# A change to a kernel

A Trainium2 kernel in Tile. Each change is traced through the code before it is run; then its result is given, and at the end why.

## The inputs

From the reference program:

~~~python
D_MODEL = 1024
BATCH = 1
SEQ = 512
DEPTH = 2
POOL_WIDTH = 256
POOL_GROUPS = 4
POOL_GROUP_DIM = POOL_WIDTH // POOL_GROUPS
POOL_WINDOWS = (2, 4, 8, 16)
ATTN_HEADS = 4
ATTN_QK_DIM = 64
ATTN_V_DIM = 2 * ATTN_QK_DIM
ATTN_QK_WIDTH = ATTN_HEADS * 2 * ATTN_QK_DIM
ATTN_WIDTH = ATTN_HEADS * ATTN_V_DIM
Q_BLOCK = 128
LRU_WIDTH = 256
LRU_BLOCKS = 4
LRU_BLOCK_DIM = LRU_WIDTH // LRU_BLOCKS
LRU_CONV_WIDTH = 4
LRU_C = 8.0
LRU_DIRECTIONS = 2
N_BRANCH = 3
D_FF = 2816
NORM_EPS = 1e-6
SUBLN_EPS = 1e-5
IN_SPLITS = (POOL_WIDTH, ATTN_QK_WIDTH, ATTN_QK_WIDTH, ATTN_WIDTH, LRU_WIDTH, LRU_WIDTH, N_BRANCH * D_MODEL)
IN_WIDTH = 256 + 512 + 512 + 512 + 256 + 256 + 3 * 1024
kernel_name = "hybrid_pool_diffattn_rglru_encoder"
_first_inputs = setup_inputs
_narrow_inputs = setup_inputs
~~~

The reference program's inputs, by name, type and shape:

~~~text
x: float32 [1, 512, 1024]
ffn1_norm: float32 [2, 1024]
ffn1_w_in: float32 [2, 1024, 5632]
ffn1_w_out: float32 [2, 2816, 1024]
mix_norm: float32 [2, 1024]
w_in: float32 [2, 1024, 5376]
pool_w: float32 [2, 4, 64, 64]
pool_scale: float32 [2, 256]
attn_lambda: float32 [2, 4, 64]
attn_subln: float32 [2, 128]
lru_conv_w: float32 [2, 4, 256]
lru_conv_b: float32 [2, 256]
lru_w_a: float32 [2, 2, 4, 64, 64]
lru_b_a: float32 [2, 2, 256]
lru_w_x: float32 [2, 2, 4, 64, 64]
lru_b_x: float32 [2, 2, 256]
lru_lambda: float32 [2, 2, 256]
w_branch_pool: float32 [2, 256, 1024]
w_branch_attn: float32 [2, 512, 1024]
w_branch_lru: float32 [2, 256, 1024]
merge_bias: float32 [2, 3, 1024]
w_out: float32 [2, 1024, 1024]
ffn2_norm: float32 [2, 1024]
ffn2_w_in: float32 [2, 1024, 5632]
ffn2_w_out: float32 [2, 2816, 1024]
final_norm: float32 [1024]
~~~

## The kernel

This version passes the check below.

~~~python
import math
from contextlib import ExitStack
import concourse.bass as bass
import concourse.tile as tile
from concourse import mybir
from concourse._compat import with_exitstack
F32 = mybir.dt.float32
F32R = mybir.dt.float32r
AF = mybir.ActivationFunctionType
ALU = mybir.AluOpType
ADD, SUB, MUL, MAX, MIN = ALU.add, ALU.subtract, ALU.mult, ALU.max, ALU.min
PSUM = bass.MemoryType.PSUM
DEPTH = 2
D = 1024
S = 512
KD = D // 128
DFF = 2816
KF = DFF // 128
NH = 4
EPS = 1e-6
SUB_EPS = 1e-5
WINDOWS = (2, 4, 8, 16)
LAM_INIT = [0.8 - 0.6 * math.exp(-0.3 * l) for l in range(DEPTH)]
SLOPES = [2.0 ** (-2.0 * (h + 1)) for h in range(NH)]
OFF_P, OFF_Q, OFF_K, OFF_V, OFF_LX, OFF_LG, OFF_G = 0, 256, 768, 1280, 1792, 2048, 2304
PCOLS = {}
NP = 0
for _name, _n in [
    ("g1", 8), ("gm", 8), ("g2", 8), ("mb", 24), ("ba", 4), ("bx", 4), ("lam", 4), ("ps", 2),
    ("sub", 1), ("cw", 8), ("cb", 2), ("lp", 4),
]:
    PCOLS[_name] = (NP, _n)
    NP += _n
NPAR = DEPTH * NP + 8
C_ID, C_ONE, C_DIST, C_EDGE, C_INVW, C_EPS = 0, 128, 256, 256 + 896, 256 + 896 + 32, 256 + 896 + 34
NCST = C_EPS + 2
SLOTS = 72
LOOK = 2
AHEAD = 2.0
class Block:
    def __init__(self, load):
        self.load = load
        self.raw = None
class Counted:
    def __init__(self, eng, fixed, rate):
        self.eng, self.fixed, self.rate, self.t = eng, fixed, rate, 0.0
    def __getattr__(self, name):
        fn = getattr(self.eng, name)
        def call(*args, **kw):
            o = kw["out"] if "out" in kw else args[0]
            n = 1
            for d in o.shape[1:]:
                n *= d
            rate = self.rate
            if name in ("tensor_copy", "tensor_scalar"):
                rate *= 0.5
            if name == "matmul" and kw["rhs"].dtype == F32:
                rate *= 4.0
            self.t += self.fixed + n * rate
            return fn(*args, **kw)
        return call
class Unit:
    def __init__(self, block, view, mm, after, nk=8, cost=5.2, shape=None):
        self.block = block
        self.view = view
        self.mm = mm
        self.after = after
        self.nk = nk
        self.cost = cost
        self.shape = shape or [8, 128]
        self.hi = self.lo = None
        self.late = 0
@with_exitstack
def trunk_kernel(ctx, tc, xT, pm, cst, bd, f1i, f1o, win, wbp, wba, wbl, wout, f2i, f2o, out):
    nc = tc.nc
    V, A, PE, SP = Counted(nc.vector, 0.075, 0.00104), Counted(nc.scalar, 0.14, 0.00083), Counted(nc.tensor, 0.0, 0.00042), nc.sync
    cp_ = ctx.enter_context(tc.tile_pool(name="const", bufs=1))
    sp = ctx.enter_context(tc.tile_pool(name="slots", bufs=SLOTS))
    rp = ctx.enter_context(tc.tile_pool(name="raw", bufs=3))
    wp = ctx.enter_context(tc.tile_pool(name="whl", bufs=3))
    dp = ctx.enter_context(tc.tile_pool(name="pad", bufs=2))
    mp = ctx.enter_context(tc.tile_pool(name="small", bufs=24))
    pp = ctx.enter_context(tc.tile_pool(name="psum", bufs=8, space=PSUM))
    def slot(dt=F32, name="s"):
        return sp.tile([128, S], dt, tag="s", name=name)
    def bank(name="ps"):
        return pp.tile([128, S], F32, tag="ps", name=name)
    def small(n=1):
        return mp.tile([128, 4], F32, tag="m", name="m")[:, 0:n]
    def f(t):
        return t.bitcast(F32)
    def hilo(src, name):
        hi, lo = slot(F32R, name + "h"), slot(F32R, name + "l")
        A.activation(out=hi, in_=src, func=AF.Copy)
        V.tensor_tensor(out=lo, in0=src, in1=f(hi), op=SUB)
        return hi, lo
    def mm3(acc, wh, wl, zh, zl, first, last):
        PE.matmul(acc, lhsT=wh, rhs=zh, start=first, stop=False)
        PE.matmul(acc, lhsT=wh, rhs=zl, start=False, stop=False)
        PE.matmul(acc, lhsT=wl, rhs=zh, start=False, stop=last)
    par = cp_.tile([128, NPAR], F32, tag="par", name="par")
    cs = cp_.tile([128, NCST], F32, tag="cst", name="cst")
    hmb = cp_.tile([128, DEPTH * 24], F32, tag="hmb", name="hmb")
    hab = cp_.tile([128, DEPTH * 8], F32, tag="hab", name="hab")
    sp4 = cp_.tile([128, DEPTH * 4], F32, tag="sp4", name="sp4")
    nlam = cp_.tile([128, DEPTH], F32, tag="nlam", name="nlam")
    subg = cp_.tile([128, DEPTH], F32, tag="subg", name="subg")
    ident = cs[:, C_ID:C_ID + 128]
    ones = cs[:, C_ONE:C_ONE + 128]
    def pc(l, name, i):
        o = l * NP + PCOLS[name][0] + i
        return par[:, o:o + 1]
    def pcs(l, name):
        o = l * NP + PCOLS[name][0]
        return par[:, o:o + PCOLS[name][1]]
    x = [None] * KD
    st = {}
    def z_chunk(m, gain):
        zh, zl = slot(F32R, "zh"), slot(F32R, "zl")
        A.activation(out=zh, in_=x[m], func=AF.Copy, scale=gain(m))
        V.scalar_tensor_tensor(out=zl, in0=x[m], scalar=gain(m), in1=f(zh), op0=MUL, op1=SUB)
        st["z"][m] = (zh, zl)
        sq_chunk(m)
    def sq_chunk(m):
        if m == 0:
            st["acc"] = slot(name="acc")
            A.activation(out=st["acc"], in_=x[m], func=AF.Square)
        else:
            q = slot(name="sq")
            A.activation(out=q, in_=x[m], func=AF.Square)
            V.tensor_tensor(out=st["acc"], in0=st["acc"], in1=q, op=ADD)
    def rsqrt_newton(y0, m):
        t, r = slot(name="nt"), slot(name="r")
        V.tensor_tensor(out=t, in0=y0, in1=y0, op=MUL)
        V.scalar_tensor_tensor(out=t, in0=t, scalar=-0.5, in1=m, op0=MUL, op1=MUL)
        V.scalar_tensor_tensor(out=r, in0=t, scalar=1.5, in1=y0, op0=ADD, op1=MUL)
        return r
    def inv_rms(acc, n, eps, col):
        ps = bank("nrm")
        PE.matmul(ps, lhsT=ones, rhs=acc, start=True, stop=True)
        y0, m = slot(name="y0"), slot(name="m")
        A.activation(out=y0, in_=ps, func=AF.Abs_reciprocal_sqrt, scale=1.0 / n, bias=cs[:, C_EPS + col:C_EPS + col + 1])
        V.tensor_scalar(out=m, in0=ps, scalar1=1.0 / n, scalar2=eps, op0=MUL, op1=ADD)
        return rsqrt_newton(y0, m)
    def norm_R():
        st["R"] = inv_rms(st.pop("acc"), D, EPS, 0)
    units = []
    hooks = {}
    def add_hook(i, fn):
        hooks.setdefault(i, []).append(fn)
    def blk(pieces):
        def load(raw):
            for dst, src in pieces:
                SP.dma_start(out=dst(raw), in_=src)
        return Block(load)
    def cols_block(w, c0, n=256):
        return blk([(
            lambda raw: raw[:, 0:8 * n].rearrange("p (k f) -> p k f", f=n),
            w[:, c0:c0 + n].rearrange("(k p) f -> p k f", p=128),
        )])
    def col_view(s, n=256, k=8, c=128):
        return lambda raw: raw[:, 0:k * n].rearrange("p (k f) -> p k f", f=n)[:, :, s * c:(s + 1) * c]
    def zmm(get_bank, nk=KD, src="z"):
        def mm(u, k0, k1):
            if k0 == 0:
                get_bank(True)
            acc = get_bank(False)
            for k in range(k0, k1):
                zh, zl = st[src][k]
                mm3(acc, u.hi[:, k * 128:(k + 1) * 128], u.lo[:, k * 128:(k + 1) * 128], zh, zl, k == 0, k == nk - 1)
        return mm
    def new_bank_fn(box):
        def g(make):
            if make:
                box["ps"] = bank()
            return box["ps"]
        return g
    def ffn(l, wi, wo, next_gain, last):
        h = [None] * KF
        def pair(j, bg, bu, s):
            box, bx2 = {}, {}
            def after_gate():
                g, th = slot(name="g"), slot(name="th")
                V.tensor_tensor(out=g, in0=box["ps"], in1=st["R"], op=MUL)
                A.activation(out=th, in_=g, func=AF.Tanh, scale=0.5)
                V.scalar_tensor_tensor(out=g, in0=th, scalar=1.0, in1=g, op0=ADD, op1=MUL)
                V.tensor_tensor(out=g, in0=g, in1=st["R"], op=MUL)
                box["g"] = g
            def after_up():
                g = box["g"]
                V.tensor_tensor(out=g, in0=bx2["ps"], in1=g, op=MUL)
                h[j] = hilo(g, "h")
            units.append(Unit(bg, col_view(s), zmm(new_bank_fn(box)), after_gate))
            units.append(Unit(bu, col_view(s), zmm(new_bank_fn(bx2)), after_up))
        for jj in range(KF // 2):
            bg, bu = cols_block(wi, jj * 256), cols_block(wi, DFF + jj * 256)
            pair(2 * jj, bg, bu, 0)
            pair(2 * jj + 1, bg, bu, 1)
        kbs = [(0, 8), (8, 15), (15, KF)]
        for cg in range(4):
            blocks = []
            for k0, k1 in kbs:
                blocks.append(blk([(
                    lambda raw, n=k1 - k0: raw[:, 0:n * 256].rearrange("p (k f) -> p k f", f=256),
                    wo[k0 * 128:k1 * 128, cg * 256:(cg + 1) * 256].rearrange("(k p) f -> p k f", p=128),
                )]))
            boxes = [{}, {}]
            order = [(b, s) for b in range(3) for s in range(2)] if cg < 3 else [(b, s) for s in range(2) for b in range(3)]
            for b, s in order:
                k0, k1 = kbs[b]
                def mm(u, a0, a1, k0=k0, k1=k1, box=boxes[s]):
                    if k0 == 0:
                        box["ps"] = bank()
                    for k in range(k0, k1):
                        o = (k - k0) * 128
                        mm3(box["ps"], u.hi[:, o:o + 128], u.lo[:, o:o + 128], h[k][0], h[k][1], k == 0, k == KF - 1)
                def after(m=2 * cg + s, box=boxes[s], fin=b == 2):
                    if not fin:
                        return
                    if m == 0:
                        st["z"] = [None] * KD
                    V.scalar_tensor_tensor(out=x[m], in0=box["ps"], scalar=0.25, in1=x[m], op0=MUL, op1=ADD)
                    if last:
                        sq_chunk(m)
                    else:
                        z_chunk(m, next_gain)
                n = k1 - k0
                units.append(Unit(blocks[b], col_view(s, 256, n), mm, after, nk=n, cost=0.65 * n, shape=[n, 128]))
    def mixer(l, side):
        g = {}
        proj = lambda off, n=256: cols_block(win[l], off, n)
        def tile128(block, s, after):
            box = {}
            units.append(Unit(block, col_view(s), zmm(new_bank_fn(box)), lambda: after(box["ps"])))
        lx, xf = [None] * 2, [None] * 2
        lru = {}
        def after_lx(c):
            def fn(ps):
                lx[c] = slot(name="lx")
                V.tensor_tensor(out=lx[c], in0=ps, in1=st["R"], op=MUL)
                if c == 1:
                    side.add("lru", lru_steps())
            return fn
        def conv(c):
            t = slot(name="xf")
            A.activation(out=t, in_=lx[c], func=AF.Identity, scale=pc(l, "cw", 2 * 2 + c), bias=pc(l, "cb", c))
            for j, (o0, o1, i0) in ((0, (2, S, 0)), (1, (1, S, 0)), (3, (0, S - 1, 1))):
                V.scalar_tensor_tensor(
                    out=t[:, o0:o1], in0=lx[c][:, i0:i0 + o1 - o0], scalar=pc(l, "cw", 2 * j + c), in1=t[:, o0:o1], op0=MUL, op1=ADD)
            xf[c] = t
            lx[c] = None
        def lru_gate(d, c):
            e = d * 2 + c
            r, i = bank("r"), bank("i")
            PE.matmul(r, lhsT=g["bd"][:, e * 128:(e + 1) * 128], rhs=xf[c], start=True, stop=True)
            PE.matmul(i, lhsT=g["bd"][:, (4 + e) * 128:(5 + e) * 128], rhs=xf[c], start=True, stop=True)
            th, a, t, ix = slot(name="thr"), slot(name="a"), slot(name="tl"), slot(name="ix")
            A.activation(out=th, in_=r, func=AF.Tanh, scale=0.5, bias=hab[:, l * 8 + e:l * 8 + e + 1])
            A.activation(out=ix, in_=i, func=AF.Tanh, scale=0.5, bias=hab[:, l * 8 + 4 + e:l * 8 + 5 + e])
            sc = sp4[:, l * 4 + e:l * 4 + e + 1]
            A.activation(out=a, in_=th, func=AF.Exp, scale=sc, bias=sc)
            A.activation(out=t, in_=th, func=AF.Tanh, scale=sc, bias=sc)
            A.activation(out=th, in_=a, func=AF.Square)
            V.scalar_tensor_tensor(out=ix, in0=ix, scalar=1.0, in1=xf[c], op0=ADD, op1=MUL)
            V.scalar_tensor_tensor(out=t, in0=th, scalar=1.0, in1=t, op0=ADD, op1=MUL)
            V.tensor_scalar(out=t, in0=t, scalar1=-1.0, scalar2=1e-26, op0=MUL, op1=MAX)
            lru[d, c] = (a, t, ix)
        def lru_root():
            for key in [k for k in lru if k[0] != "h"]:
                a, m, ix = lru[key]
                y0 = slot(name="y0")
                A.activation(out=y0, in_=m, func=AF.Abs_reciprocal_sqrt)
                lru[key] = (a, m, ix, y0)
        def lru_scan(d, c):
            a, m, ix, y0 = lru.pop((d, c))
            V.tensor_tensor(out=m, in0=m, in1=y0, op=MUL)
            V.tensor_tensor(out=y0, in0=m, in1=y0, op=MUL)
            V.tensor_scalar(out=y0, in0=y0, scalar1=-0.25, scalar2=0.75, op0=MUL, op1=ADD)
            V.tensor_tensor(out=m, in0=m, in1=y0, op=MUL)
            V.tensor_tensor(out=m, in0=m, in1=ix, op=MUL)
            hh = slot(name="hs")
            if d == 0:
                V.tensor_tensor_scan(out=hh, data0=a, data1=m, initial=0.0, op0=MUL, op1=ADD)
            else:
                V.tensor_tensor_scan(out=hh[:, ::-1], data0=a[:, ::-1], data1=m[:, ::-1], initial=0.0, op0=MUL, op1=ADD)
            lru["h", d, c] = hh
        def lru_out(c):
            hs = lru.pop(("h", 0, c))
            V.tensor_tensor(out=hs, in0=hs, in1=lru.pop(("h", 1, c)), op=ADD)
            V.scalar_tensor_tensor(out=hs, in0=hs, scalar=0.5, in1=g.pop(("gelu", c)), op0=MUL, op1=MUL)
            g["lru", c] = hilo(hs, "lr")
        def lru_steps():
            yield 2.2, lambda: conv(0)
            yield 2.2, lambda: conv(1)
            for c in range(2):
                for d in range(2):
                    yield 1.8, lambda d=d, c=c: lru_gate(d, c)
                yield 0.1, lru_root
                for d in range(2):
                    yield 3.6, lambda d=d, c=c: lru_scan(d, c)
            while ("gelu", 1) not in g:
                yield None, None
            for c in range(2):
                yield 2.0, lambda c=c: lru_out(c)
        def after_lg(c):
            def fn(ps):
                t, q = slot(name="lg"), slot(name="lq")
                V.tensor_tensor(out=t, in0=ps, in1=st["R"], op=MUL)
                A.activation(out=q, in_=t, func=AF.Square)
                k = math.sqrt(2.0 / math.pi)
                V.tensor_scalar(out=q, in0=q, scalar1=0.044715 * k, scalar2=k, op0=MUL, op1=ADD)
                V.tensor_tensor(out=q, in0=q, in1=t, op=MUL)
                A.activation(out=q, in_=q, func=AF.Tanh)
                V.scalar_tensor_tensor(out=t, in0=q, scalar=1.0, in1=t, op0=ADD, op1=MUL)
                g["gelu", c] = t
            return fn
        pads = {}
        def after_p(c):
            def fn(ps):
                P = dp.tile([128, 544], F32, tag="pad", name="pad")
                V.memset(P[:, 0:16], 0.0)
                V.memset(P[:, 528:544], 0.0)
                V.tensor_tensor(out=P[:, 16:528], in0=ps, in1=st["R"], op=MUL)
                pads[c] = P
                if c == 0:
                    side.add("pool", pool_steps())
            return fn
        def pool_win(c):
            P = pads.pop(c)
            W, o = dp.tile([128, 544], F32, tag="pad", name="padw"), slot(name="pw")
            tt = lambda out_, i0, i1: V.tensor_tensor(out=out_, in0=i0, in1=i1, op=ADD)
            if c == 0:
                tt(o[0:64], P[0:64, 15:527], P[0:64, 16:528])
                tt(W[64:128, 0:543], P[64:128, 0:543], P[64:128, 1:544])
                tt(o[64:128], W[64:128, 14:526], W[64:128, 16:528])
            else:
                tt(W[:, 0:543], P[:, 0:543], P[:, 1:544])
                tt(W[:, 0:541], W[:, 0:541], W[:, 2:543])
                tt(o[0:64], W[0:64, 12:524], W[0:64, 16:528])
                tt(W[64:128, 0:537], W[64:128, 0:537], W[64:128, 4:541])
                tt(o[64:128], W[64:128, 8:520], W[64:128, 16:528])
            e0 = C_EDGE + c * 16
            for t0, k in ((0, 0), (S - 8, 8)):
                V.tensor_tensor(out=o[:, t0:t0 + 8], in0=o[:, t0:t0 + 8], in1=cs[:, e0 + k:e0 + k + 8], op=MUL)
            V.scalar_tensor_tensor(out=o, in0=o, scalar=cs[:, C_INVW + c:C_INVW + c + 1], in1=P[:, 16:528], op0=MUL, op1=SUB)
            g["pw", c] = o
        def pool_mm(c):
            ps = bank("pool")
            PE.matmul(ps, lhsT=g["bd"][:, (8 + c) * 128:(9 + c) * 128], rhs=g.pop(("pw", c)), start=True, stop=True)
            hi, lo = slot(F32R, "ph"), slot(F32R, "pl")
            A.activation(out=hi, in_=ps, func=AF.Copy, scale=pc(l, "ps", c))
            V.scalar_tensor_tensor(out=lo, in0=ps, scalar=pc(l, "ps", c), in1=f(hi), op0=MUL, op1=SUB)
            g["pool", c] = (hi, lo)
        def pool_steps():
            for c in range(2):
                while c not in pads:
                    yield None, None
                yield 3.5, lambda c=c: pool_win(c)
            for c in range(2):
                yield 0.7, lambda c=c: pool_mm(c)
        vt, qk = [None] * 4, {}
        def v_rows(box):
            ps = bank("rt")
            for t in range(4):
                PE.transpose(ps[:, t * 128:(t + 1) * 128], st["R"][:, t * 128:(t + 1) * 128], ident)
            rc = small(4)
            V.tensor_copy(out=rc, in_=ps.rearrange("p (t c) -> p t c", c=128)[:, :, 0:1].rearrange("p t c -> p (t c)"))
            box["rc"] = rc
        def v_units():
            box = {}
            for q in range(2):
                b = blk([(
                    lambda raw: raw.rearrange("p (k f) -> p k f", f=512),
                    win[l][q * 512:(q + 1) * 512, OFF_V:OFF_V + 512].rearrange("(k p) f -> p k f", p=128),
                )])
                for s in range(2):
                    def mm(u, a0, a1, kk=q * 4 + s * 2):
                        if kk == 0:
                            box["ps"] = [bank("v") for _ in range(4)]
                        for t in range(4):
                            for k in (kk, kk + 1):
                                zh, zl = st["z"][k]
                                o = (k - kk) * 512
                                wh, wl = u.hi[:, o:o + 512], u.lo[:, o:o + 512]
                                th, tl = zh[:, t * 128:(t + 1) * 128], zl[:, t * 128:(t + 1) * 128]
                                acc = box["ps"][t]
                                PE.matmul(acc, lhsT=th, rhs=wh, start=k == 0, stop=False)
                                PE.matmul(acc, lhsT=th, rhs=wl, start=False, stop=False)
                                PE.matmul(acc, lhsT=tl, rhs=wh, start=False, stop=k == KD - 1)
                    def after(q=q, s=s):
                        if (q, s) == (0, 0):
                            v_rows(box)
                        if (q, s) != (1, 1):
                            return
                        for t in range(4):
                            hi, lo = slot(F32R, "vh"), slot(F32R, "vl")
                            rc = box["rc"][:, t:t + 1]
                            A.activation(out=hi, in_=box["ps"][t], func=AF.Copy, scale=rc)
                            V.scalar_tensor_tensor(out=lo, in0=box["ps"][t], scalar=rc, in1=f(hi), op0=MUL, op1=SUB)
                            vt[t] = (hi, lo)
                    units.append(Unit(
                        b, lambda raw, s=s: raw.rearrange("p (k f) -> p k f", f=512)[:, 2 * s:2 * s + 2, :],
                        mm, after, shape=[2, 512]))
        def after_q(h):
            def fn(ps):
                t = slot(name="q")
                V.scalar_tensor_tensor(out=t, in0=ps, scalar=-0.125 / SLOPES[h], in1=st["R"], op0=MUL, op1=MUL)
                qa = [slot(F32R, "qa0"), slot(F32R, "qa1")]
                for m in range(2):
                    a, b = slice(64 * m, 64 * m + 64), slice(64 - 64 * m, 128 - 64 * m)
                    A.activation(out=qa[m][a], in_=t[a], func=AF.Copy)
                    V.tensor_tensor(out=qa[m][b], in0=t[a], in1=f(qa[m])[a], op=SUB)
                qk["q", h] = qa
            return fn
        def after_k(h):
            def fn(ps):
                t = slot(name="k")
                V.tensor_tensor(out=t, in0=ps, in1=st["R"], op=MUL)
                kh = [slot(F32R, "kh0"), slot(F32R, "kh1")]
                kl = slot(F32R, "kl")
                for m in range(2):
                    a, b = slice(64 * m, 64 * m + 64), slice(64 - 64 * m, 128 - 64 * m)
                    A.activation(out=kh[m][a], in_=t[a], func=AF.Copy)
                    V.tensor_tensor(out=kl[a], in0=t[a], in1=f(kh[m])[a], op=SUB)
                    A.activation(out=kh[m][b], in_=t[a], func=AF.Copy)
                qk["k", h] = (kh, kl)
                if h == 0:
                    side.add("sc", score_steps())
                    side.add("av", av_steps())
            return fn
        wts = {}
        progress = {"t": -1}
        def score(h, qb):
            qa, (kh, kl) = qk["q", h], qk["k", h]
            ss = small(4)
            e = []
            for m in range(2):
                r = slice(64 * m, 64 * m + 64)
                ps = bank("sc")
                qs = slice(qb * 128, qb * 128 + 128)
                PE.matmul(ps, lhsT=qa[m][:, qs], rhs=kh[m], start=True, stop=False)
                PE.matmul(ps, lhsT=qa[m][r, qs], rhs=kl[r], start=False, stop=True)
                t = slot(name="e")
                c0 = C_DIST + 384 - 128 * qb
                V.tensor_tensor_reduce(
                    out=t, in0=ps, in1=cs[:, c0:c0 + S], op0=ADD, op1=MIN, scale=SLOPES[h], scalar=3.0e38, accum_out=ss[:, m:m + 1])
                A.activation(out=t, in_=t, func=AF.Exp, scale=-1.0, bias=ss[:, m:m + 1], accum_out=ss[:, 2 + m:3 + m])
                e.append(t)
            rs = small(2)
            V.reciprocal(rs, ss[:, 2:4])
            V.tensor_tensor(out=rs[:, 1:2], in0=rs[:, 1:2], in1=nlam[:, l:l + 1], op=MUL)
            A.activation(out=e[0], in_=e[0], func=AF.Copy, scale=rs[:, 0:1])
            V.scalar_tensor_tensor(out=e[0], in0=e[1], scalar=rs[:, 1:2], in1=e[0], op0=MUL, op1=ADD)
            wts[h, qb] = e[0]
            if qb == 3:
                del qk["q", h], qk["k", h]
        def score_steps():
            for h in range(NH):
                for qb in range(4):
                    while ("q", h) not in qk or ("k", h) not in qk or (h > 0 and qb >= 2 and progress["t"] < h - 1):
                        yield None, None
                    yield 2.3, lambda h=h, qb=qb: score(h, qb)
        wT, av = {}, {}
        def transp(h, kb):
            ps = bank("wT")
            for qb in range(4):
                PE.transpose(ps[:, qb * 128:(qb + 1) * 128], wts[h, qb][:, kb * 128:(kb + 1) * 128], ident)
            hi, lo = slot(F32R, "wh"), slot(F32R, "wl")
            A.activation(out=hi, in_=ps, func=AF.Copy)
            V.tensor_tensor(out=lo, in0=ps, in1=f(hi), op=SUB)
            wT[h, kb] = (hi, lo)
            if kb == 3:
                for qb in range(4):
                    del wts[h, qb]
                progress["t"] = h
        def avmm(h, kb):
            if kb == 0:
                av[h] = bank("av")
            vh, vl = vt[kb]
            wh, wl = wT.pop((h, kb))
            es = slice(h * 128, h * 128 + 128)
            mm3(av[h], vh[:, es], vl[:, es], wh, wl, kb == 0, kb == 3)
        def subln_sq(h):
            o, q = slot(name="o"), slot(name="oq")
            V.tensor_copy(out=o, in_=av.pop(h))
            A.activation(out=q, in_=o, func=AF.Square)
            g["o", h] = (o, q)
        def subln(h):
            o, q = g.pop(("o", h))
            r = inv_rms(q, 128, SUB_EPS, 1)
            V.scalar_tensor_tensor(out=o, in0=o, scalar=subg[:, l:l + 1], in1=r, op0=MUL, op1=MUL)
            g["attn", h] = hilo(o, "at")
        def av_steps():
            for h in range(NH):
                while (h, 3) not in wts:
                    yield None, None
                yield 1.2, lambda h=h: (transp(h, 0), transp(h, 1))
                yield 1.2, lambda h=h: (transp(h, 2), transp(h, 3), avmm(h, 0), avmm(h, 1))
                yield 0.6, lambda h=h: (avmm(h, 2), avmm(h, 3), subln_sq(h))
                yield 3.6, lambda h=h: subln(h)
        def after_gate(b, c):
            def fn(ps):
                t = slot(name="gt")
                V.tensor_tensor(out=t, in0=ps, in1=st["R"], op=MUL)
                o = l * 24 + b * 8 + c
                A.activation(out=t, in_=t, func=AF.Tanh, scale=0.5, bias=hmb[:, o:o + 1])
                g["gate", b, c] = t
            return fn
        def gates(b, cpair):
            block = proj(OFF_G + b * D + cpair * 256)
            for s in range(2):
                tile128(block, s, after_gate(b, cpair * 2 + s))
        def y02(cpair):
            cs0 = slice(cpair * 256, cpair * 256 + 256)
            b = blk([
                (lambda raw: raw[:, 0:512].rearrange("p (k f) -> p k f", f=256), wbp[l][:, cs0].rearrange("(k p) f -> p k f", p=128)),
                (lambda raw: raw[:, 512:1024].rearrange("p (k f) -> p k f", f=256), wbl[l][:, cs0].rearrange("(k p) f -> p k f", p=128)),
            ])
            box = {}
            def mm(u, a0, a1):
                while not all((n, c) in g for n in ("pool", "lru") for c in range(2)):
                    assert side.run(True)
                for s in range(2):
                    for bi, n in enumerate(("pool", "lru")):
                        ps = box[s, bi] = bank("y")
                        for k in range(2):
                            o = (bi * 2 + k) * 256 + s * 128
                            mm3(ps, u.hi[:, o:o + 128], u.lo[:, o:o + 128], *g[n, k], k == 0, k == 1)
                if cpair == 3:
                    for n in ("pool", "lru"):
                        for c in range(2):
                            del g[n, c]
            def after():
                for s in range(2):
                    c = cpair * 2 + s
                    t0, t2 = g.pop(("gate", 0, c)), g.pop(("gate", 2, c))
                    V.scalar_tensor_tensor(out=t0, in0=t0, scalar=1.0, in1=box[s, 0], op0=ADD, op1=MUL)
                    V.scalar_tensor_tensor(out=t2, in0=t2, scalar=1.0, in1=box[s, 1], op0=ADD, op1=MUL)
                    V.tensor_tensor(out=t0, in0=t0, in1=t2, op=ADD)
                    g["part", c] = t0
            units.append(Unit(b, lambda raw: raw[:, 0:1024].rearrange("p (k f) -> p k f", f=256), mm, after, shape=[4, 256]))
        def y1(cpair):
            b = blk([(
                lambda raw: raw[:, 0:1024].rearrange("p (k f) -> p k f", f=256),
                wba[l][:, cpair * 256:cpair * 256 + 256].rearrange("(k p) f -> p k f", p=128),
            )])
            box = {}
            def mm(u, a0, a1):
                while not all(("attn", h) in g for h in range(NH)):
                    assert side.run(True)
                for s in range(2):
                    ps = box[s] = bank("y1")
                    for k in range(4):
                        o = k * 256 + s * 128
                        mm3(ps, u.hi[:, o:o + 128], u.lo[:, o:o + 128], *g["attn", k], k == 0, k == 3)
                if cpair == 3:
                    for k in range(4):
                        del g["attn", k]
            def after():
                if cpair == 0:
                    st["mg"] = [None] * KD
                for s in range(2):
                    c = cpair * 2 + s
                    t, p = g.pop(("gate", 1, c)), g.pop(("part", c))
                    V.scalar_tensor_tensor(out=t, in0=t, scalar=1.0, in1=box[s], op0=ADD, op1=MUL)
                    V.tensor_tensor(out=t, in0=t, in1=p, op=ADD)
                    st["mg"][c] = hilo(t, "mg")
            units.append(Unit(b, lambda raw: raw[:, 0:1024].rearrange("p (k f) -> p k f", f=256), mm, after, shape=[4, 256]))
        def load_bd():
            g["bd"] = cp_.tile([128, 1280], F32, tag="bd", name="bd")
            SP.dma_start(out=g["bd"], in_=bd[l])
        n0 = len(units)
        b = proj(OFF_LX)
        for c in range(2):
            tile128(b, c, after_lx(c))
        add_hook(n0, load_bd)
        v_units()
        def qkheads(h0):
            bq, bk = proj(OFF_Q + h0 * 128), proj(OFF_K + h0 * 128)
            for s in range(2):
                tile128(bq, s, after_q(h0 + s))
            for s in range(2):
                tile128(bk, s, after_k(h0 + s))
        qkheads(0)
        b = proj(OFF_P)
        for c in range(2):
            tile128(b, c, after_p(c))
        b = proj(OFF_LG)
        for c in range(2):
            tile128(b, c, after_lg(c))
        gates(0, 0)
        gates(2, 0)
        gates(1, 0)
        gates(0, 1)
        gates(2, 1)
        qkheads(2)
        y02(0)
        gates(1, 1)
        gates(0, 2)
        gates(2, 2)
        y02(1)
        gates(1, 2)
        gates(0, 3)
        gates(2, 3)
        y02(2)
        gates(1, 3)
        y02(3)
        for cpair in range(4):
            y1(cpair)
        for cg in range(4):
            b = cols_block(wout[l], cg * 256)
            for s in range(2):
                box = {}
                def after(m=2 * cg + s, box=box):
                    if m == 0:
                        st["z"] = [None] * KD
                    V.scalar_tensor_tensor(out=x[m], in0=box["ps"], scalar=0.5, in1=x[m], op0=MUL, op1=ADD)
                    z_chunk(m, lambda mm_: pc(l, "g2", mm_))
                units.append(Unit(b, col_view(s), zmm(new_bank_fn(box), src="mg"), after))
    class Side:
        def __init__(self):
            self.threads = []
        def add(self, name, gen):
            self.threads.append([name, gen, None])
        def run(self, force=False):
            did = False
            low = PE.t - 6.0
            V.t, A.t = max(V.t, low), max(A.t, low)
            for t in list(self.threads):
                if t[2] is None:
                    t[2] = next(t[1], "end")
                    if t[2] == "end":
                        self.threads.remove(t)
                        continue
                    if t[2][1] is None:
                        t[2] = None
                        continue
                cost, fn = t[2]
                if not force and max(V.t, A.t) + cost > PE.t + AHEAD:
                    continue
                fn()
                did = True
                t[2] = None
            return did
    side = Side()
    def prologue():
        SP.dma_start(out=par, in_=pm)
        for m in range(KD):
            x[m] = slot(name="x")
        for m in range(2):
            SP.dma_start(out=x[m], in_=xT[m * 128:(m + 1) * 128, :])
    def prologue2():
        for m in range(2, KD):
            SP.dma_start(out=x[m], in_=xT[m * 128:(m + 1) * 128, :])
        SP.dma_start(out=cs, in_=cst)
    def prologue3():
        st["z"] = [None] * KD
        for m in range(KD):
            z_chunk(m, lambda mm_: pc(0, "g1", mm_))
    def derived():
        for l in range(DEPTH):
            V.tensor_scalar(out=hmb[:, l * 24:l * 24 + 24], in0=pcs(l, "mb"), scalar1=0.5, scalar2=None, op0=MUL)
            V.tensor_scalar(out=hab[:, l * 8:l * 8 + 4], in0=pcs(l, "ba"), scalar1=0.5, scalar2=None, op0=MUL)
            V.tensor_scalar(out=hab[:, l * 8 + 4:l * 8 + 8], in0=pcs(l, "bx"), scalar1=0.5, scalar2=None, op0=MUL)
            V.tensor_scalar(out=subg[:, l:l + 1], in0=pcs(l, "sub"), scalar1=1.0 - LAM_INIT[l], scalar2=None, op0=MUL)
            lam = pcs(l, "lam")
            w, q, s, p = small(4), small(4), small(4), small(4)
            A.activation(out=w, in_=lam, func=AF.Abs)
            A.activation(out=w, in_=w, func=AF.Exp, scale=-1.0)
            V.tensor_scalar(out=q, in0=w, scalar1=2.0, scalar2=None, op0=ADD)
            V.reciprocal(q, q)
            V.tensor_tensor(out=s, in0=w, in1=q, op=MUL)
            V.tensor_tensor(out=q, in0=s, in1=s, op=MUL)
            V.memset(p, 1.0 / 19.0)
            for n in (17, 15, 13, 11, 9, 7, 5, 3, 1):
                V.tensor_tensor(out=p, in0=p, in1=q, op=MUL)
                V.tensor_scalar(out=p, in0=p, scalar1=1.0 / n, scalar2=None, op0=ADD)
            V.tensor_tensor(out=p, in0=p, in1=s, op=MUL)
            V.tensor_scalar(out=w, in0=lam, scalar1=-1.0, scalar2=0.0, op0=MUL, op1=MAX)
            V.scalar_tensor_tensor(out=w, in0=p, scalar=2.0, in1=w, op0=MUL, op1=ADD)
            V.tensor_scalar(out=sp4[:, l * 4:l * 4 + 4], in0=w, scalar1=-4.0, scalar2=None, op0=MUL)
            lp = pcs(l, "lp")
            pr = small(2)
            V.tensor_tensor(out=pr[:, 0:1], in0=lp[:, 0:1], in1=lp[:, 1:2], op=MUL)
            V.tensor_tensor(out=pr[:, 1:2], in0=lp[:, 2:3], in1=lp[:, 3:4], op=MUL)
            ps = bank("lam")
            PE.matmul(ps[:, 0:2], lhsT=ones, rhs=pr, start=True, stop=True)
            e = small(2)
            A.activation(out=e, in_=ps[:, 0:2], func=AF.Exp)
            V.tensor_tensor(out=nlam[:, l:l + 1], in0=e[:, 1:2], in1=e[:, 0:1], op=SUB)
            V.tensor_scalar(out=nlam[:, l:l + 1], in0=nlam[:, l:l + 1], scalar1=-LAM_INIT[l], scalar2=None, op0=ADD)
    starts = {}
    def phase(fn, late):
        n = len(units)
        fn()
        for u in units[n:n + 2]:
            u.late = late
        starts[n] = late
    for l in range(DEPTH):
        phase(lambda: ffn(l, f1i[l], f1o[l], lambda m, l=l: pc(l, "gm", m), False), 1)
        n = len(units)
        mixer(l, side)
        for u in units[n:n + 2]:
            u.late = 1
        starts[n] = 1
        nw = len(units) - 8
        for u in units[nw:nw + 2]:
            u.late = 2
        last = l == DEPTH - 1
        phase(lambda: ffn(l, f2i[l], f2o[l], None if last else (lambda m, l=l: pc(l + 1, "g1", m)), last), 1)
    blocks = []
    for u in units:
        if not blocks or all(b is not u.block for b in blocks[-4:]):
            blocks.append(u.block)
    last_use = {}
    for i, u in enumerate(units):
        last_use[id(u.block)] = i
    state = {"dma": 0, "split": 0, "held": 0}
    def loads():
        while state["dma"] < len(blocks) and state["held"] < 3:
            b = blocks[state["dma"]]
            b.raw = rp.tile([128, 2048], F32, tag="raw", name="raw")
            b.load(b.raw)
            state["dma"] += 1
            state["held"] += 1
    def split(i):
        u = units[i]
        a, c = u.shape
        n = a * c
        u.hi = wp.tile([128, 1024], F32R, tag="wh", name="wh")
        u.lo = wp.tile([128, 1024], F32R, tag="wl", name="wl")
        src = u.view(u.block.raw)
        hi = u.hi[:, 0:n].rearrange("p (k f) -> p k f", f=c)
        lo = u.lo[:, 0:n].rearrange("p (k f) -> p k f", f=c)
        A.activation(out=hi, in_=src, func=AF.Copy)
        V.tensor_tensor(out=lo, in0=src, in1=f(hi), op=SUB)
        if last_use[id(u.block)] == i:
            u.block.raw = None
            state["held"] -= 1
            loads()
    def splits_to(i):
        while state["split"] < len(units) and state["split"] <= i:
            split(state["split"])
            state["split"] += 1
    def finish(i):
        u = units[i]
        u.after()
        u.hi = u.lo = None
        for fn in hooks.get(i, []):
            fn()
    with tc.manual_schedule():
        prologue()
        loads()
        prologue2()
        prologue3()
        i = 0
        while i < len(units):
            u = units[i]
            if u.late:
                w = units[i + 1]
                splits_to(i + 2)
                u.mm(u, 0, u.nk - u.late)
                if i in starts:
                    norm_R()
                w.mm(w, 0, w.nk - w.late)
                u.mm(u, u.nk - u.late, u.nk)
                w.mm(w, w.nk - w.late, w.nk)
                splits_to(i + 3)
                finish(i)
                finish(i + 1)
                i += 2
                if i == 2:
                    derived()
            else:
                splits_to(i + LOOK)
                u.mm(u, 0, u.nk)
                finish(i)
                side.run()
                i += 1
        r = inv_rms(st.pop("acc"), D, EPS, 0)
        for m in range(KD):
            o = DEPTH * NP + m
            V.scalar_tensor_tensor(out=x[m], in0=x[m], scalar=par[:, o:o + 1], in1=r, op0=MUL, op1=MUL)
            SP.dma_start(out=out[m * 128:(m + 1) * 128, :], in_=x[m])
_OUTS = [((1024, 512), "float32")]
def _constants():
    import numpy as np
    c = np.zeros((128, NCST), np.float32)
    c[:, C_ID:C_ID + 128] = np.eye(128, dtype=np.float32)
    c[:, C_ONE:C_ONE + 128] = 1.0
    c[:, C_DIST:C_DIST + 896] = np.abs(np.arange(128)[:, None] - (np.arange(896)[None, :] - 384))
    t = np.arange(S)
    for gr, w in enumerate(WINDOWS):
        count = np.minimum(t + w - w // 2, S) - np.maximum(t - w // 2, 0)
        ratio = w / count
        rows = slice((gr % 2) * 64, (gr % 2) * 64 + 64)
        e = C_EDGE + (gr // 2) * 16
        c[rows, e:e + 8] = ratio[:8]
        c[rows, e + 8:e + 16] = ratio[S - 8:]
        c[rows, C_INVW + gr // 2] = 1.0 / w
    c[:, C_EPS] = EPS
    c[:, C_EPS + 1] = SUB_EPS
    return c
def _columns(a):
    import numpy as np
    return np.ascontiguousarray(np.asarray(a).reshape(-1, 128).T)
def kernel(**inputs):
    import numpy as np
    import concourse.bacc as _bacc
    import concourse.tile as _tile
    from concourse import mybir as _mybir
    from concourse.bass_utils import run_bass_kernel_spmd as _run
    i = {k: np.asarray(v) for k, v in inputs.items()}
    xT = np.ascontiguousarray(i["x"][0].T)
    pm = np.zeros((128, NPAR), np.float32)
    bd = np.zeros((DEPTH, 128, 10, 128), np.float32)
    for l in range(DEPTH):
        cols = {
            "g1": _columns(i["ffn1_norm"][l]), "gm": _columns(i["mix_norm"][l]), "g2": _columns(i["ffn2_norm"][l]),
            "mb": _columns(i["merge_bias"][l]), "ba": _columns(i["lru_b_a"][l]), "bx": _columns(i["lru_b_x"][l]),
            "lam": _columns(i["lru_lambda"][l]), "ps": _columns(i["pool_scale"][l]), "sub": _columns(i["attn_subln"][l]),
            "cw": _columns(i["lru_conv_w"][l]), "cb": _columns(i["lru_conv_b"][l]),
        }
        for name, a in cols.items():
            o = l * NP + PCOLS[name][0]
            pm[:, o:o + a.shape[1]] = a
        o = l * NP + PCOLS["lp"][0]
        pm[0:64, o:o + 4] = i["attn_lambda"][l].T
        for s in range(2):
            r = slice(64 * s, 64 * s + 64)
            for c in range(2):
                for d in range(2):
                    bd[l, r, d * 2 + c, r] = i["lru_w_a"][l, d, 2 * c + s]
                    bd[l, r, 4 + d * 2 + c, r] = i["lru_w_x"][l, d, 2 * c + s]
                bd[l, r, 8 + c, r] = i["pool_w"][l, 2 * c + s]
    pm[:, DEPTH * NP:] = _columns(i["final_norm"])
    given = {
        "xT": xT, "pm": pm, "cst": _constants(), "bd": bd.reshape(DEPTH, 128, 1280),
        "f1i": i["ffn1_w_in"], "f1o": i["ffn1_w_out"], "win": i["w_in"], "wbp": i["w_branch_pool"],
        "wba": i["w_branch_attn"], "wbl": i["w_branch_lru"], "wout": i["w_out"],
        "f2i": i["ffn2_w_in"], "f2o": i["ffn2_w_out"],
    }
    nc = _bacc.Bacc("TRN2", target_bir_lowering=False, num_devices=1)
    arrays, args = {}, []
    for name, a in given.items():
        a = np.ascontiguousarray(a)
        arrays[f"in_{name}_dram"] = a
        args.append(nc.dram_tensor(f"in_{name}_dram", a.shape, _mybir.dt.from_np(a.dtype), kind="ExternalInput").ap())
    for n, (shape, dtype) in enumerate(_OUTS):
        dt = _mybir.dt.from_np(np.dtype(dtype))
        args.append(nc.dram_tensor(f"out_{n}_dram", shape, dt, kind="ExternalOutput").ap())
    with _tile.TileContext(nc) as tc:
        trunk_kernel(tc, *args)
    r = _run(nc, [arrays], core_ids=[0])
    got = r.results[0]["out_0_dram"]
    return np.ascontiguousarray(got.T).reshape(1, 512, 1024)
~~~

## The check

Each version is built for the chip and then run in the instruction-level simulator with its race detector on. The run must end, and the outputs must be finite and agree with the reference within bounds. A version can fail by a data race, a semaphore race, a deadlock, NaN or inf, wrong values, a read of memory that it has not written, or a refusal by the build. The simulator fills memory that was never written with NaN and refuses most reads of bytes that still belong to an earlier tile. Tile gives a tile its slot at its first write; tiles of one tag take their slots in the order in which the code first writes them, while other ready work may be reordered; a deadlock over slots is found when the kernel is built.

## Change 1, to the kernel above

~~~diff
--- before.py
+++ after.py
@@ -26,17 +26,19 @@
 PCOLS = {}
 NP = 0
 for _name, _n in [
-    ("g1", 8), ("gm", 8), ("g2", 8), ("mb", 24), ("ba", 4), ("bx", 4), ("lam", 4), ("ps", 2),
+    ("g1", 8), ("gm", 8), ("g2", 8), ("mb", 24), ("bab", 8), ("ps", 2),
     ("sub", 1), ("cw", 8), ("cb", 2), ("lp", 4),
 ]:
     PCOLS[_name] = (NP, _n)
     NP += _n
-NPAR = DEPTH * NP + 8
+LAM0 = DEPTH * NP
+FIN0 = LAM0 + DEPTH * 4
+NPAR = FIN0 + 8
 C_ID, C_ONE, C_DIST, C_EDGE, C_INVW, C_EPS = 0, 128, 256, 256 + 896, 256 + 896 + 32, 256 + 896 + 34
 NCST = C_EPS + 2
 SLOTS = 72
 LOOK = 2
-AHEAD = 2.0
+AHEAD = 4.0
 class Block:
     def __init__(self, load):
         self.load = load
@@ -86,7 +88,7 @@
     def bank(name="ps"):
         return pp.tile([128, S], F32, tag="ps", name=name)
     def small(n=1):
-        return mp.tile([128, 4], F32, tag="m", name="m")[:, 0:n]
+        return mp.tile([128, 8], F32, tag="m", name="m")[:, 0:n]
     def f(t):
         return t.bitcast(F32)
     def hilo(src, name):
@@ -139,6 +141,7 @@
         ps = bank("nrm")
         PE.matmul(ps, lhsT=ones, rhs=acc, start=True, stop=True)
         y0, m = slot(name="y0"), slot(name="m")
+        A.t += 2.6
         A.activation(out=y0, in_=ps, func=AF.Abs_reciprocal_sqrt, scale=1.0 / n, bias=cs[:, C_EPS + col:C_EPS + col + 1])
         V.tensor_scalar(out=m, in0=ps, scalar1=1.0 / n, scalar2=eps, op0=MUL, op1=ADD)
         return rsqrt_newton(y0, m)
@@ -266,6 +269,7 @@
             V.tensor_scalar(out=t, in0=t, scalar1=-1.0, scalar2=1e-26, op0=MUL, op1=MAX)
             lru[d, c] = (a, t, ix)
         def lru_root():
+            A.t += 2.6
             for key in [k for k in lru if k[0] != "h"]:
                 a, m, ix = lru[key]
                 y0 = slot(name="y0")
@@ -322,7 +326,8 @@
                 V.memset(P[:, 528:544], 0.0)
                 V.tensor_tensor(out=P[:, 16:528], in0=ps, in1=st["R"], op=MUL)
                 pads[c] = P
-                if c == 0:
+                pool_win(c)
+                if c == 1:
                     side.add("pool", pool_steps())
             return fn
         def pool_win(c):
@@ -352,10 +357,6 @@
             V.scalar_tensor_tensor(out=lo, in0=ps, scalar=pc(l, "ps", c), in1=f(hi), op0=MUL, op1=SUB)
             g["pool", c] = (hi, lo)
         def pool_steps():
-            for c in range(2):
-                while c not in pads:
-                    yield None, None
-                yield 3.5, lambda c=c: pool_win(c)
             for c in range(2):
                 yield 0.7, lambda c=c: pool_mm(c)
         vt, qk = [None] * 4, {}
@@ -593,9 +594,9 @@
         gates(1, 0)
         gates(0, 1)
         gates(2, 1)
-        qkheads(2)
         y02(0)
         gates(1, 1)
+        qkheads(2)
         gates(0, 2)
         gates(2, 2)
         y02(1)
@@ -620,13 +621,15 @@
     class Side:
         def __init__(self):
             self.threads = []
-        def add(self, name, gen):
-            self.threads.append([name, gen, None])
+            self.gap = 0
+        def add(self, name, gen, wait=1):
+            self.threads.append([name, gen, None, self.gap + wait])
         def run(self, force=False):
             did = False
-            low = PE.t - 6.0
-            V.t, A.t = max(V.t, low), max(A.t, low)
+            self.gap += 1
             for t in list(self.threads):
+                if t[3] >= self.gap and not force:
+                    continue
                 if t[2] is None:
                     t[2] = next(t[1], "end")
                     if t[2] == "end":
@@ -657,38 +660,52 @@
         st["z"] = [None] * KD
         for m in range(KD):
             z_chunk(m, lambda mm_: pc(0, "g1", mm_))
-    def derived():
-        for l in range(DEPTH):
-            V.tensor_scalar(out=hmb[:, l * 24:l * 24 + 24], in0=pcs(l, "mb"), scalar1=0.5, scalar2=None, op0=MUL)
-            V.tensor_scalar(out=hab[:, l * 8:l * 8 + 4], in0=pcs(l, "ba"), scalar1=0.5, scalar2=None, op0=MUL)
-            V.tensor_scalar(out=hab[:, l * 8 + 4:l * 8 + 8], in0=pcs(l, "bx"), scalar1=0.5, scalar2=None, op0=MUL)
-            V.tensor_scalar(out=subg[:, l:l + 1], in0=pcs(l, "sub"), scalar1=1.0 - LAM_INIT[l], scalar2=None, op0=MUL)
-            lam = pcs(l, "lam")
-            w, q, s, p = small(4), small(4), small(4), small(4)
+    def derived_steps():
+        def halves():
+            for l in range(DEPTH):
+                V.tensor_scalar(out=hmb[:, l * 24:l * 24 + 24], in0=pcs(l, "mb"), scalar1=0.5, scalar2=None, op0=MUL)
+                V.tensor_scalar(out=hab[:, l * 8:l * 8 + 8], in0=pcs(l, "bab"), scalar1=0.5, scalar2=None, op0=MUL)
+                V.tensor_scalar(out=subg[:, l:l + 1], in0=pcs(l, "sub"), scalar1=1.0 - LAM_INIT[l], scalar2=None, op0=MUL)
+        n = DEPTH * 4
+        lam = par[:, LAM0:LAM0 + n]
+        w, q, s, p = small(n), small(n), small(n), small(n)
+        def start():
             A.activation(out=w, in_=lam, func=AF.Abs)
             A.activation(out=w, in_=w, func=AF.Exp, scale=-1.0)
             V.tensor_scalar(out=q, in0=w, scalar1=2.0, scalar2=None, op0=ADD)
             V.reciprocal(q, q)
             V.tensor_tensor(out=s, in0=w, in1=q, op=MUL)
             V.tensor_tensor(out=q, in0=s, in1=s, op=MUL)
-            V.memset(p, 1.0 / 19.0)
-            for n in (17, 15, 13, 11, 9, 7, 5, 3, 1):
-                V.tensor_tensor(out=p, in0=p, in1=q, op=MUL)
-                V.tensor_scalar(out=p, in0=p, scalar1=1.0 / n, scalar2=None, op0=ADD)
-            V.tensor_tensor(out=p, in0=p, in1=s, op=MUL)
+            V.memset(p, 0.0)
+        def series(ns):
+            for k in ns:
+                V.scalar_tensor_tensor(out=p, in0=p, scalar=1.0 / k, in1=q, op0=ADD, op1=MUL)
+        def end():
+            V.scalar_tensor_tensor(out=p, in0=p, scalar=1.0, in1=s, op0=ADD, op1=MUL)
             V.tensor_scalar(out=w, in0=lam, scalar1=-1.0, scalar2=0.0, op0=MUL, op1=MAX)
             V.scalar_tensor_tensor(out=w, in0=p, scalar=2.0, in1=w, op0=MUL, op1=ADD)
-            V.tensor_scalar(out=sp4[:, l * 4:l * 4 + 4], in0=w, scalar1=-4.0, scalar2=None, op0=MUL)
-            lp = pcs(l, "lp")
-            pr = small(2)
-            V.tensor_tensor(out=pr[:, 0:1], in0=lp[:, 0:1], in1=lp[:, 1:2], op=MUL)
-            V.tensor_tensor(out=pr[:, 1:2], in0=lp[:, 2:3], in1=lp[:, 3:4], op=MUL)
+            V.tensor_scalar(out=sp4, in0=w, scalar1=-4.0, scalar2=None, op0=MUL)
+        pr = small(2 * DEPTH)
+        def lam_dot():
+            for l in range(DEPTH):
+                lp = pcs(l, "lp")
+                V.tensor_tensor(out=pr[:, 2 * l:2 * l + 1], in0=lp[:, 0:1], in1=lp[:, 1:2], op=MUL)
+                V.tensor_tensor(out=pr[:, 2 * l + 1:2 * l + 2], in0=lp[:, 2:3], in1=lp[:, 3:4], op=MUL)
+        def lam_sum():
             ps = bank("lam")
-            PE.matmul(ps[:, 0:2], lhsT=ones, rhs=pr, start=True, stop=True)
-            e = small(2)
-            A.activation(out=e, in_=ps[:, 0:2], func=AF.Exp)
-            V.tensor_tensor(out=nlam[:, l:l + 1], in0=e[:, 1:2], in1=e[:, 0:1], op=SUB)
-            V.tensor_scalar(out=nlam[:, l:l + 1], in0=nlam[:, l:l + 1], scalar1=-LAM_INIT[l], scalar2=None, op0=ADD)
+            PE.matmul(ps[:, 0:2 * DEPTH], lhsT=ones, rhs=pr, start=True, stop=True)
+            e = small(2 * DEPTH)
+            A.activation(out=e, in_=ps[:, 0:2 * DEPTH], func=AF.Exp)
+            for l in range(DEPTH):
+                V.tensor_tensor(out=nlam[:, l:l + 1], in0=e[:, 2 * l + 1:2 * l + 2], in1=e[:, 2 * l:2 * l + 1], op=SUB)
+                V.tensor_scalar(out=nlam[:, l:l + 1], in0=nlam[:, l:l + 1], scalar1=-LAM_INIT[l], scalar2=None, op0=ADD)
+        yield 0.5, halves
+        yield 0.8, start
+        yield 0.8, lambda: series((19, 17, 15, 13, 11))
+        yield 0.8, lambda: series((9, 7, 5, 3))
+        yield 0.8, end
+        yield 0.4, lam_dot
+        yield 0.4, lam_sum
     starts = {}
     def phase(fn, late):
         n = len(units)
@@ -744,6 +761,7 @@
             state["split"] += 1
     def finish(i):
         u = units[i]
+        V.t, A.t = max(V.t, PE.t), max(A.t, PE.t)
         u.after()
         u.hi = u.lo = None
         for fn in hooks.get(i, []):
@@ -770,7 +788,7 @@
                 finish(i + 1)
                 i += 2
                 if i == 2:
-                    derived()
+                    side.add("derived", derived_steps())
             else:
                 splits_to(i + LOOK)
                 u.mm(u, 0, u.nk)
@@ -779,7 +797,7 @@
                 i += 1
         r = inv_rms(st.pop("acc"), D, EPS, 0)
         for m in range(KD):
-            o = DEPTH * NP + m
+            o = FIN0 + m
             V.scalar_tensor_tensor(out=x[m], in0=x[m], scalar=par[:, o:o + 1], in1=r, op0=MUL, op1=MUL)
             SP.dma_start(out=out[m * 128:(m + 1) * 128, :], in_=x[m])
 _OUTS = [((1024, 512), "float32")]
@@ -817,13 +835,14 @@
     for l in range(DEPTH):
         cols = {
             "g1": _columns(i["ffn1_norm"][l]), "gm": _columns(i["mix_norm"][l]), "g2": _columns(i["ffn2_norm"][l]),
-            "mb": _columns(i["merge_bias"][l]), "ba": _columns(i["lru_b_a"][l]), "bx": _columns(i["lru_b_x"][l]),
-            "lam": _columns(i["lru_lambda"][l]), "ps": _columns(i["pool_scale"][l]), "sub": _columns(i["attn_subln"][l]),
+            "mb": _columns(i["merge_bias"][l]), "bab": np.concatenate([_columns(i["lru_b_a"][l]), _columns(i["lru_b_x"][l])], axis=1),
+            "ps": _columns(i["pool_scale"][l]), "sub": _columns(i["attn_subln"][l]),
             "cw": _columns(i["lru_conv_w"][l]), "cb": _columns(i["lru_conv_b"][l]),
         }
         for name, a in cols.items():
             o = l * NP + PCOLS[name][0]
             pm[:, o:o + a.shape[1]] = a
+        pm[:, LAM0 + 4 * l:LAM0 + 4 * l + 4] = _columns(i["lru_lambda"][l])
         o = l * NP + PCOLS["lp"][0]
         pm[0:64, o:o + 4] = i["attn_lambda"][l].T
         for s in range(2):
@@ -833,7 +852,7 @@
                     bd[l, r, d * 2 + c, r] = i["lru_w_a"][l, d, 2 * c + s]
                     bd[l, r, 4 + d * 2 + c, r] = i["lru_w_x"][l, d, 2 * c + s]
                 bd[l, r, 8 + c, r] = i["pool_w"][l, 2 * c + s]
-    pm[:, DEPTH * NP:] = _columns(i["final_norm"])
+    pm[:, FIN0:] = _columns(i["final_norm"])
     given = {
         "xT": xT, "pm": pm, "cst": _constants(), "bd": bd.reshape(DEPTH, 128, 1280),
         "f1i": i["ffn1_w_in"], "f1o": i["ffn1_w_out"], "win": i["w_in"], "wbp": i["w_branch_pool"],
~~~

### Trace

1. The diff in order.
   - PCOLS: `ba`/`bx` become `bab`; `lam` moves to LAM0; final norm moves to FIN0; AHEAD goes from 2 to 4.
   - `small` tiles widen to 8 columns (tag "m").
   - `A.t += 2.6` in `inv_rms` and `lru_root`.
   - `pool_win` runs inside `after_p`; `pool_steps` keeps only the matmuls (tags "pad", "s").
   - `qkheads(2)` moves behind `y02(0)` and `gates(1, 1)`.
   - Side: a waiting gap is added and the `low` clamp removed.
   - `derived` becomes a side thread.
   - `finish` raises V.t and A.t to PE.t.
   - Host packing follows the new columns.

2. Parameter columns. NP is 73, LAM0 = 146, FIN0 = 154, NPAR = 162, as before. `bab` holds ba in 0-3 and bx in 4-7, which is what `hab[:, l * 8 + e]` and `l * 8 + 4 + e` read. Lambda for layer l sits at 146+4l, and `sp4` takes all 8 columns in that order. `pm[:, FIN0:]` takes 8 columns. Closed.

3. Series. From p = 0, `(p + 1/k) * q` over 19..3 and then `(p + 1) * s` is the old Horner chain with its steps regrouped. `start` writes w, q, s and p before `series` reads them. Operands are fp32 SBUF on V and A. `lam_sum` writes 4 columns of one bank, then A reads them. Closed.

4. Are `hab`, `hmb`, `sp4` and `nlam` written before use? The thread is added after unit 1. Each non-late FFN unit runs one step if max(V, A) + 0.8 ≤ PE + 4. A gate/up `after` costs V at most about 2 us, so seven steps finish well within the 66 units before the mixer. Closed.

5. Space, per partition:
   - slots 147456, raw 24576, whl 24576, pad 4352, small 768;
   - par 648, cst 4752, hmb 192, hab 64, sp4 32, nlam and subg 16, bd 5120.

   The sum is 212552 against about 208 KiB (the Trainium skill's SBUF page: 224 less 16). With 32-byte padding it is 212640, and the small tiles do not grow then. It fits.

6. Pool. `pads[c] = P` stands before `pool_win(c)`, which pops it. Tag "pad" has two slots, and P and W of c=0 have their last reads in `pool_win(0)` before c=1 writes. g["pw"] is set before `pool_mm`. Closed.

7. Which side steps can now run unforced? `finish` lifts V.t to at least PE.t, then a gate's `after` adds 0.075 + 512·0.00104 = 0.61. `lru_scan` and `subln` cost 3.6, so 4.21 > 4 and they never run at a gate unit. A score (2.3) gives 2.91 and runs. It adds 1.98 to V and 0.86 to PE, so a following `transp` (1.2) reaches about 2.9 and runs in the same pass. Does the stall overfill the 72 slots of tag "s"? Counts follow, with lifetime from first write to last access.

8. Up to `y02(0)`. Base is x 8, z 16, R 1, vt 8 = 33. lru halts at `lru_scan(0,0)` with a, m, ix, y0 twice plus xf[1] = 9; gelu 2; pool 4: total 48. K units cost A 2.26; scores start at the first of ten gate units. Gate 4 gives (0,3) and `transp` 0,1. At gate 5, kb=2 stands at 48 + 5 gates + 4 wts + 5 qk of h1 + 1 + 6 wT = 69. At gate 10 the count is 48+10+4+2 = 64. It fits.

9. `y02(0)` forces nine passes. lru ends, and av does subln(0), all of h1, and subln(1). The largest count is about 67. No pass lacks progress, so the assert holds. Left: 33 + pool 4 + lru 4 + attn 4 + gates 10 = 55; its `after` turns four gates into two parts, giving 53.

10. After the moved block. `gates(1,1)` gives 55, and `qkheads(2)` adds 5 per head: 65. K h3 costs 2.26 + 2.3 > 4, so no score runs there. Units of `gates(0,2)`, `gates(2,2)`:
    - unit 3: 68, two wts, then e0 and e1 = 72;
    - unit 4: its gate makes 65+4+3 = 72; at qb=3, qa[0] and kh[0] die after the m=0 matmuls, so e0 and e1 fit. Afterwards 69 - 5 + 4 = 68; (2,3) is now set, so the same pass runs `transp(2,0)` and `transp(2,1)`: 72.

    Exactly full, with no overrun yet.

11. `y02(1)` pops four gates and keeps two parts: 70. Its `after` costs V six ops, 3.65, so neither a score nor `transp` (4.85) runs. Recount: 33 + pool 4 + lru 4 + attn 4 + part 4 + gates (1,0),(1,1),(0,2),(2,2) 8 + qk of h3 5 + wts of h2 4 + wT 4 = 70.

12. First unit of `gates(1,2)`: the gate tile makes 71. The pass reaches "sc" before "av". `h > 0 and qb >= 2 and progress["t"] < h - 1` does not hold back h=3, qb=0, so `score(3,0)` runs. `t = slot(name="e")` for m=0 is tile 72 and lives at least until `in1=e[0]`; for m=1 it is tile 73. No slot dies in between: h3's q and k serve qb 1-3, wts of h2 and wT wait for the next av step, and z, R and vt are read later. The steps that free wT (`avmm(2,0)`) are written after this, and `transp(2,2)` wants slots behind e1 in tag order.

13. Could reordering rescue it? The `avmm` matmuls need only banks and written wT, so a free scheduler might hoist them past the waiting write. The body stands under `tc.manual_schedule()`, and what that permits is not printed. Taken as written, the slot wait depends on later work.

14. Other places. PSUM: v holds 4 banks, rt 1, and a gate step 2 at most, so eight suffice. Values agree with the old kernel. The leading finding is the demand for 73 of 72 slots at `score(3,0)` in layer 0, set by the fixed cost clocks and so the same in every build. The forecast is a slot deadlock found at build, with some doubt from reordering.

Verdict before the run: it deadlocks (chance of passing: 32 in 100).

### Result

The version passed the check.

## Why change 1 passed

A near version deadlocked:

~~~text
DeadlockException: Deadlock detected!
Tile raw_4244 (needed by I-4245, InstDMACopy from kernel.py::157) is waiting for a slot of tag 'raw' (without tag= or offset=, a tile's tag is its name) of pool 'raw' (bufs=3); all of that tag's slots are held by raw_3646, raw_3685, raw_3767.
Tile padw_3811 (needed by I-3814, InstTensorTensor from kernel.py::62) is waiting for a slot of tag 'pad' of pool 'pad' (bufs=2); all of that tag's slots are held by pad_2962, pad_3015.
If the tiles on a line above must be live at the same time, raise bufs= for their tag or give some of them another tag.
  line 874, in kernel: with _tile.TileContext(nc) as tc:
~~~

From that version to this one:

~~~diff
--- before.py
+++ after.py
@@ -327,5 +327,6 @@
                 V.tensor_tensor(out=P[:, 16:528], in0=ps, in1=st["R"], op=MUL)
                 pads[c] = P
-                if c == 0:
+                pool_win(c)
+                if c == 1:
                     side.add("pool", pool_steps())
             return fn
@@ -357,8 +358,4 @@
             g["pool", c] = (hi, lo)
         def pool_steps():
-            for c in range(2):
-                while c not in pads:
-                    yield None, None
-                yield 3.5, lambda c=c: pool_win(c)
             for c in range(2):
                 yield 0.7, lambda c=c: pool_mm(c)
@@ -598,7 +595,7 @@
         gates(0, 1)
         gates(2, 1)
-        qkheads(2)
         y02(0)
         gates(1, 1)
+        qkheads(2)
         gates(0, 2)
         gates(2, 2)
~~~

The tag that blocked the near version is "pad", with `bufs=2`. Each `pool_win` needs its input `P` and a second tile `W`, and `P` is read up to the closing `in1=P[:, 16:528]`.

The passing version calls `pool_win(c)` directly after `pads[c] = P`. The first writes therefore go P0, W0, P1, W1. P0 and W0 have had their last reads in the code before P1 asks for a slot, so two slots are enough.

The near version left `pool_win` to a side thread added at c = 0. `self.gap + wait`, tested by `t[3] >= self.gap and not force`, skips the run directly after that unit. P1 is therefore written before W0. P0 cannot be released, because its last read follows W0's use. The message shows this: `padw_3811` waits while `pad_2962` and `pad_3015` hold both slots. The blocked `raw` tile likely follows from it.

The original kernel had the same steps but no such gap, and its `finish` did not raise V.t to PE.t, so `side.run()` could place `pool_win(0)` before the second pool unit.

The rule comes from the check's text and the message: first writes take slots in code order. Slots of tag "s" passed in the run; their exact peak is not established here.

On a chip. No chip run of this version is shown, and a pass in the simulator leaves that open.

The trace in hindsight. Steps 10 to 12 went wrong, through an omission in step 9. Its slot counts hold, but it forces nine passes and never adds their cost to `V.t`. Four scans, two gates, two `lru_out`, two `subln` and two transpose pairs charge V roughly 30 us, while PE gains about 9, plus 5 for the unit's own matmuls. `max(V.t, PE.t)` in `finish` lifts a lagging clock and never lowers a leading one.

V therefore leaves `y02(0)` about 20 us ahead. The two gates and four q/k units recover only some 16, so `max(V.t, A.t) + cost > PE.t + AHEAD` likely still bars the score that step 10 places at the first unit of `gates(0,2)`. The 73 of step 12 rests on that timetable. The run refutes the deadlock drawn from it, though it does not show the count. Step 12 also let the waiting write of `t` hold back everything written after it: `avmm(2, 0)` is TensorE work that reads a written wT and writes only a bank, so it could free wT while VectorE waits.

Step 14 called the demand "the same in every build" without this sum. Step 13 already doubted that a slot wait in written order must bind. Step 6 was right and closed the real pad risk.

To carry over. When a two-slot tag serves an input and a scratch tile, write out the order of first writes across both loop trips, especially if a side thread may delay the consumer. When a cost clock gates that thread, carry forced work into the clock before fixing which step runs where.
